# A change to a kernel

A Trainium2 kernel in Tile. Each change is traced through the code before it is run; then its result is given, and at the end why.

## The inputs

From the reference program:

~~~python
D_MODEL = 1024
BATCH = 1
SEQ = 1024
DEPTH = 2
N_MIXERS = 4
DN_ALPHA = (2.0 * DEPTH) ** 0.25
DN_BETA = (8.0 * DEPTH) ** -0.25
LN_EPS = 1e-5
GDN_HEADS = 8
GDN_DK = D_MODEL // GDN_HEADS
GDN_DV = D_MODEL // GDN_HEADS
GDN_CONV = 4
GDN_CHUNK = 64
RET_HEADS = 4
RET_DK = D_MODEL // RET_HEADS
RET_DV = 2 * D_MODEL // RET_HEADS
RET_CHUNK = 128
RET_ROPE_BASE = 10000.0
GMLP_CHUNK = 128
GMLP_WIDTH = 2 * D_MODEL
GMLP_GROUPS = 8
SB_HEADS = 16
SB_DH = D_MODEL // SB_HEADS
SB_BLOCK = 128
FFN_HIDDEN = ((8 * D_MODEL // 3 + 255) // 256) * 256
FFN_CONV = 3
kernel_name = 'hybrid_interleaved_gdn_ret_gmlp_sb_trunk'
F32 = jnp.float32
_drawn_inputs = setup_inputs
def setup_inputs(seed: int = 0) -> dict:
    key = jax.random.key(seed)
    ks = jax.random.split(key, 32)
    D, F = D_MODEL, FFN_HIDDEN
    def nrm(i, shape, scale):
        return jax.random.normal(ks[i], shape, F32) * scale
    gdn_qkv = 2 * GDN_HEADS * GDN_DK + GDN_HEADS * GDN_DV
    gdn_in = gdn_qkv + GDN_HEADS * GDN_DV + 2 * GDN_HEADS
    ret_in = 2 * RET_HEADS * RET_DK + 2 * RET_HEADS * RET_DV
    a_vals = jax.random.uniform(ks[14], (GDN_HEADS,), F32, 1.0, 16.0)
    dt = jnp.exp(jax.random.uniform(ks[15], (GDN_HEADS,), F32, math.log(1e-3), math.log(1e-1)))
    return {
        'x': nrm(0, (BATCH, SEQ, D), 1.0),
        'c': nrm(1, (BATCH, D), 1.0),
        'cond_w': nrm(2, (D, D), D ** -0.5),
        'cond_b': nrm(3, (D,), 0.01),
        'ada_w': nrm(4, (DEPTH, D, 6 * D), 0.1 * D ** -0.5),
        'ada_b': nrm(5, (DEPTH, 6 * D), 0.01),
        'ln_g': 1.0 + nrm(6, (DEPTH, 2, D), 0.02),
        'ln_b': nrm(7, (DEPTH, 2, D), 0.02),
        'ffn_up': nrm(8, (DEPTH, D, 2 * F), D ** -0.5),
        'ffn_conv_w': nrm(9, (DEPTH, FFN_CONV, F), FFN_CONV ** -0.5),
        'ffn_conv_b': nrm(10, (DEPTH, F), 0.01),
        'ffn_down': nrm(11, (DEPTH, F, D), DN_BETA * F ** -0.5),
        'gdn_w_in': nrm(12, (D, gdn_in), D ** -0.5),
        'gdn_conv_w': nrm(13, (GDN_CONV, gdn_qkv), GDN_CONV ** -0.5),
        'gdn_a_log': jnp.log(a_vals),
        'gdn_dt_bias': dt + jnp.log(-jnp.expm1(-dt)),
        'gdn_norm_w': 1.0 + nrm(16, (GDN_DV,), 0.02),
        'gdn_w_out': nrm(17, (GDN_HEADS * GDN_DV, D), DN_BETA * (GDN_HEADS * GDN_DV) ** -0.5),
        'ret_w_in': nrm(18, (D, ret_in), D ** -0.5),
        'ret_w_out': nrm(19, (RET_HEADS * RET_DV, D), DN_BETA * (RET_HEADS * RET_DV) ** -0.5),
        'gmlp_w_in': nrm(20, (D, 2 * GMLP_WIDTH), D ** -0.5),
        'gmlp_ln_g': 1.0 + nrm(21, (GMLP_WIDTH,), 0.02),
        'gmlp_ln_b': nrm(22, (GMLP_WIDTH,), 0.02),
        'gmlp_w_s': nrm(23, (GMLP_GROUPS, GMLP_CHUNK, GMLP_CHUNK), GMLP_CHUNK ** -0.5),
        'gmlp_b_s': 1.0 + nrm(24, (GMLP_GROUPS, GMLP_CHUNK), 0.01),
        'gmlp_w_out': nrm(25, (GMLP_WIDTH, D), DN_BETA * GMLP_WIDTH ** -0.5),
        'sb_w_in': nrm(26, (D, 3 * D), D ** -0.5),
        'sb_w_out': nrm(27, (D, D), DN_BETA * D ** -0.5),
    }
def setup_inputs(seed=0):
    import zlib
    import numpy as np
    out = dict(_drawn_inputs(seed))
    spreads = {}
    factors = {'cond_b': 32.393, 'ada_b': 4.77, 'ffn_conv_b': 8.0, 'gdn_norm_w': 22.961}
    for name, (base, spread) in spreads.items():
        noise = np.random.default_rng([zlib.crc32(name.encode()), seed]).standard_normal(out[name].shape)
        drawn = base * np.exp(spread * noise) if base else spread * noise
        out[name] = __import__('jax').numpy.asarray(drawn.astype(out[name].dtype))
    for name, factor in factors.items():
        out[name] = (out[name] * factor).astype(out[name].dtype)
    return out
~~~

## The kernel

This version passes the check below. Parts that the changes do not touch are left out, as marked.

~~~python
import math
from contextlib import ExitStack, nullcontext
import numpy as np
import concourse.bass as bass
from concourse import mybir
from concourse._compat import with_exitstack
F32 = mybir.dt.float32
F32R = mybir.dt.float32r
AF = mybir.ActivationFunctionType
ALU = mybir.AluOpType
AX = mybir.AxisListType
P = 128
D = 1024
S = 1024
KT = D // P
HALF = 512
NCH = S // P
GH = 8
RH = 4
F = 2816
NF = F // P
HP = 3000
ABLK = ("11", "12", "22", "S1", "S2", "S3", "S4")
ALPHA = 4.0 ** 0.25
BAL = {"r11": 0, "r12": 0, "r22": 0, "rS1": 0, "rS2": 0, "rS3": 0, "rS4": 0, "rw21": 0, "rwT1": 0, "rwT2": 0, "rwT3": 0, "rwT4": 0, "rn": 0, "rh": 1, "011": 0, "012": 0, "022": 0, "0S1": 0, "0S2": 0, "0S3": 0, "0S4": 0, "0w21": 0, "0wT1": 0, "0wT2": 0, "0wT3": 0, "0wT4": 0, "0n": 1, "0h": 0, "f11": 0, "f12": 0, "f22": 0, "fS1": 0, "fS2": 0, "fS3": 0, "fS4": 0, "fw21": 0, "fwT1": 0, "fwT2": 0, "fwT3": 0, "fwT4": 0, "fn": 1, "fh": 0, "gw": 99, "gh": 0, "gn": 3, "b1": 0, "b2": 0, "b3": 0, "b4": 0, "bT": 0, "ba": 0, "rw11": 0, "rw22": 0, "0w11": 0, "0w22": 0, "fw11": 0, "fw22": 0}
LN_EPS = 1e-5
@with_exitstack
def trunk_kernel(ctx: ExitStack, tc, A):
    nc = tc.nc
    pe, act, dve, pool, sp = nc.tensor, nc.scalar, nc.vector, nc.gpsimd, nc.sync
    cp = ctx.enter_context(tc.tile_pool(name="cp", bufs=1))
    sb = ctx.enter_context(tc.tile_pool(name="sb", bufs=1))
    ps = ctx.enter_context(tc.tile_pool(name="ps", bufs=4, space=bass.MemoryType.PSUM))
    dr = ctx.enter_context(tc.tile_pool(name="dr", bufs=1, space=bass.MemoryType.DRAM))
    BUFS = {"hTa": 8, "hTb": 8, "qkv": 20, "aux": 4, "auh": 8, "lane": 4, "cv": 4, "ada": 1,
            "wr": 2, "wh": 2, "wl": 2, "t2": 3, "sm": 14, "sm2": 6, "st": 8, "s8": 6, "S": 4, "qx": 3, "fs": 1, "xT": 2}
    def tl(tag, shape, dt=F32, name=None):
        return sb.tile(shape, dt, tag=tag, name=name or tag, bufs=BUFS[tag])
    def two(tag, dt=F32, name=None):
        if tag in ("qkv", "auh"):
            return tl(tag, [P, HALF], dt, name), tl(tag, [P, HALF], dt, name)
        t = tl(tag, [P, 2, HALF], dt, name)
        return t[:, 0], t[:, 1]
    def ct(name, shape, dt=F32):
        return cp.tile(shape, dt, tag=name, name=name)
    def acc_tile():
        return ps.tile([P, HALF], F32, tag="acc", name="acc", bufs=4)
    def mm_tile():
        return ps.tile([P, HALF], F32, tag="mm", name="mm", bufs=2)
    def sc_tile():
        return ps.tile([P, HALF], F32, tag="sc", name="sc", bufs=2)
    def acc4():
        return [acc_tile(), acc_tile(), acc_tile(), acc_tile()]
    def bc(ap, n):
        return ap.unsqueeze(2).to_broadcast([ap.shape[0], ap.shape[1], n])
    def bm(ap, n):
        return ap.unsqueeze(1).to_broadcast([ap.shape[0], n, ap.shape[1]])
    def v4(ap):
        return ap.rearrange("p (c f) -> p c f", f=P)
    def flat(ap):
        return ap.rearrange("p a b -> p (a b)")
    def hs(half):
        return slice(half * HALF, (half + 1) * HALF)
    xs = [dr.tile([S, D], F32, tag=f"xs{i}", name=f"xs{i}") for i in range(3)]
    oTd = [dr.tile([GH, P, S], F32, tag="oTd0", name="oTd0")]
    def split(dst_h, dst_l, src, eng=dve):
        act.activation(dst_h, src, AF.Copy)
        eng.tensor_tensor(dst_l, src, dst_h, ALU.subtract)
    anchor = {}
    def after(key):
        return tc.issue_after(anchor[key].ins) if key in anchor else nullcontext()
    def kn(ap):
        return ap.rearrange("p (k n) -> p k n", n=P)
    def load_w(src, tags=("wh", "wl"), raw="wr", eng=dve):
        wr = tl(raw, [P, D])
        anchor["w"] = sp.dma_start(wr, src)
        wh = tl(tags[0], [P, D], F32R, name="wh")
        wl = tl(tags[1], [P, D], F32R, name="wl")
        split(wh, wl, wr, eng)
        return kn(wh), kn(wl)
    def mm3(acc, w, k, hl, first, last, mm=pe.matmul):
        wh, wl = w
        mm(acc, wl[:, k], hl[0], start=first, stop=False)
        mm(acc, wh[:, k], hl[1], start=False, stop=False)
        mm(acc, wh[:, k], hl[0], start=False, stop=last)
    bg, pend = [], []
    bg_ps = [None]
    bg_tag = ["wr"]
    def bg_step(tile=mm_tile):
        bg_ps[0] = tile
        for p in pend:
            p[0] -= 1
        while pend and (pend[0][0] <= 0 or not bg):
            pend.pop(0)[1]()
            if not bg:
                break
        if bg:
            nxt = bg.pop(0)()
            if nxt:
                pend.append(list(nxt))
    def gemm_feat(src, hT_, step=True):
        w = load_w(src)
        accs = [acc_tile() for _ in hT_]
        for a, ht in zip(accs, hT_):
            for k in range(KT):
                mm3(a, w, k, ht[k], k == 0, k == KT - 1)
        if step:
            bg_step(acc_tile)
        return accs
    cT = ct("cT", [P, KT])
# ... lines 111 to 123 left out
    def col_sum(a, tile=None):
        pt = (tile or mm_tile)()
        for j in range(4 * len(a)):
            pe.matmul(pt[:, j:j + 1], a[j // 4][:, j % 4 * P:j % 4 * P + P], ones[:, 0:1], start=True, stop=True)
        return pt
    def by_cols(banks, w, v, k):
        for j, bank in enumerate(banks):
            pe.matmul(bank[:, 0:1], w[:, j * P:(j + 1) * P], v[:, k:k + 1], start=(k == 0), stop=(k == KT - 1))
    a0 = tl("t2", [P, HALF], name="mva")
    cbank = acc4()
    for k in range(KT):
        w = two("hTa", F32, "mvw")
        for hf in range(2):
            sp.dma_start(w[hf], A["cond_w"][k * P:(k + 1) * P, hs(hf)])
# ... lines 138 to 147 left out
    def vcol(name):
        a, n = VC[name]
        return vc[:, a:a + n]
# ... lines 151 to 159 left out
    def bias_cols(i, j):
        return ada_b[:, i * 48 + j * 8:i * 48 + j * 8 + 8]
    def row_load(src, key=None, eng=sp, tag="auh"):
        t = two(tag, F32, "rowb")
        with after(key):
            for hf in range(2):
                eng.dma_start(t[hf], src[:, hs(hf)].to_broadcast([P, HALF]))
        return t
    def bg_ada(i, j, kind):
        box = {}
        def unit(nh, kp):
            wr = tl(bg_tag[0], [P, 2, HALF], name="mvw")
            c0 = j * D + nh * HALF
            sp.dma_start(wr, A["ada_w"][i, kp * 256:(kp + 1) * 256, c0:c0 + HALF].rearrange("(a p) n -> p a n", p=P))
            return 2 if bg_tag[0] == "xT" else 1, lambda: work(nh, kp, wr)
        def work(nh, kp, wr):
            if kp == 0:
                box["a"] = tl("ada", [P, HALF])
            a = box["a"]
            for kk in range(2):
                k = kp * 2 + kk
                if k == 0:
                    dve.tensor_scalar(a, wr[:, 0], e[:, 0:1], None, ALU.mult)
                else:
                    dve.scalar_tensor_tensor(a, wr[:, kk], e[:, k:k + 1], a, ALU.mult, ALU.add)
            if kp < KT // 2 - 1:
                return
            if kind == "col":
                if nh == 0:
                    vecs[i, j] = ct(f"v{i}{j}", [P, KT])
                gs = slice(4 * nh, 4 * nh + 4)
                v, b = vecs[i, j][:, gs], bias_cols(i, j)[:, gs]
                tp, pt = bg_ps[0](), tl("sm2", [P, 4], name="cs")
                for g in range(4):
                    pe.transpose(tp[:, g * P:(g + 1) * P], a[:, g * P:(g + 1) * P], ident)
                for g in range(4):
                    act.activation(a[:, g * P:(g + 1) * P], tp[:, g * P:(g + 1) * P], AF.Copy, accum_out=pt[:, g:g + 1])
                if j in (1, 2, 4):
                    dve.scalar_tensor_tensor(v, pt, 1.0, b, ALU.add, ALU.add)
                else:
                    dve.tensor_add(v, pt, b)
            else:
                if nh == 0:
                    rows[i, j] = row_load(A["ada_b"][i:i + 1, j * D:(j + 1) * D], ("x", i))
                g = rows[i, j][nh]
                pt = bg_ps[0]()
                pe.matmul(pt, ones, a, start=True, stop=True)
                dve.scalar_tensor_tensor(g, pt, 1.0, g, ALU.add, ALU.add)
        for nh in range(2):
            for kp in range(KT // 2):
                bg.append(lambda nh=nh, kp=kp: unit(nh, kp))
    def fold(i, which, ln_idx):
        sh, sc = vecs[i, 3 * which], vecs[i, 1 + 3 * which]
        g = ln_gc[:, ln_idx * 8:ln_idx * 8 + 8]
        b = ln_bc[:, ln_idx * 8:ln_idx * 8 + 8]
        scale = ct(f"fs{i}{which}", [P, KT])
        shift = ct(f"fh{i}{which}", [P, KT])
        dve.tensor_mul(scale, sc, g)
        dve.tensor_mul(shift, sc, b)
        dve.tensor_add(shift, shift, sh)
        return scale, shift
    def build_one(tag, xts, scale, shift, f, eng=dve):
        pt = mm_tile()
        for t in range(4):
            pe.transpose(pt[:, t * P:(t + 1) * P], xts[t][:, f * P:(f + 1) * P], ident)
        tmp = tl("t2", [P, HALF])
        act.activation(tmp, pt, AF.Identity, bias=shift[:, f:f + 1], scale=scale[:, f:f + 1])
        ht = two(tag, F32R, "hT")
        split(ht[0], ht[1], tmp, eng)
        return ht
    def build_hT(tag, xts, scale, shift, fr=range(KT)):
        return [build_one(tag, xts, scale, shift, f) for f in fr]
    def load_row(src, half, t, key=None, tag="lane"):
        xt = tl(tag, [P, D], name="xt")
        r0 = half * HALF + t * P
        with after(key), after("w" if key is None else None):
            sp.dma_start(xt, src[r0:r0 + P, :])
        return xt
    def mma(acc, t, a, w, first, last, mm):
        sl = slice(t * P, (t + 1) * P)
        mm(acc, a[1][:, sl], w[0], start=first, stop=False)
        mm(acc, a[0][:, sl], w[1], start=False, stop=False)
        mm(acc, a[0][:, sl], w[0], start=False, stop=last)
    def normalize(xt, mv, on_act):
        if on_act:
            dve.scalar_tensor_tensor(mv[:, 2:3], mv[:, 0:1], -1.0, mv[:, 3:4], ALU.mult, ALU.mult)
            act.activation(xt, xt, AF.Identity, bias=mv[:, 2:3], scale=mv[:, 3:4])
        else:
            dve.tensor_scalar(xt, xt, mv[:, 0:1], mv[:, 3:4], ALU.subtract, ALU.mult)
    def proj_ln(half, nk, get_hl, wsrc, xsrc, G, key=None, final=None, hooks=(), per=2, tag="lane", done=None):
        hooks = list(hooks)
        xts = []
# ... lines 252 to 257 left out
        def mmt(acc, t, hl, w, kk, first, last):
            sl = slice(t * P, (t + 1) * P)
            wh, wl = w
            ns = slice(kk * 4, kk * 4 + 4)
            pe.matmul(acc, hl[1][:, sl], wh[:, ns], start=first, stop=False)
            pe.matmul(acc, hl[0][:, sl], wl[:, ns], start=False, stop=False)
            pe.matmul(acc, hl[0][:, sl], wh[:, ns], start=False, stop=last)
        for nh in range(2):
# ... lines 266 to 286 left out
            for t in range(4):
# ... lines 288 to 294 left out
                if nh == 1:
                    xt = xts[t]
                    mv = tl("s8", [P, 4], name="mv")
                    dve.bn_aggr(mv[:, 0:2], stats[t])
                    dve.tensor_scalar(mv[:, 2:3], mv[:, 1:2], LN_EPS, None, ALU.add)
                    pool.tensor_tensor(mv[:, 3:4], mv[:, 2:3], mhalf[:, 0:1], ALU.pow)
                    if final is None:
                        normalize(xt, mv, BAL["gn"] & 1 << half)
                    else:
                        (gB, bB), dst = final
                        r0 = half * HALF + t * P
                        for h2 in range(2):
                            dve.scalar_tensor_tensor(xt[:, hs(h2)], xt[:, hs(h2)], mv[:, 0:1], gB[h2],
                                                     ALU.subtract, ALU.mult)
                            dve.scalar_tensor_tensor(xt[:, hs(h2)], xt[:, hs(h2)], mv[:, 3:4], bB[h2],
                                                     ALU.mult, ALU.add)
                            sp.dma_start(dst[r0:r0 + P, hs(h2)], xt[:, hs(h2)])
        if done:
            for k in range(nk - 4, nk):
                done(k)
        while hooks:
            hooks.pop(0)()
        return xts
    def ln_store(half, t, xts, dst, key):
        r0 = half * HALF + t * P
        anchor[key] = act.dma_start(dst[r0:r0 + P, :], xts[t])
    def gain_rows(n, key, tag="auh"):
        return [row_load(A[nm][n:n + 1, :], key, sp, tag) for nm in ("ln_g", "ln_b")]
    xg = [dr.tile([S, D], F32, tag=f"xg{i}", name=f"xg{i}") for i in range(3)]
    def bg_gain(n, src, dst):
        gb = []
        def unit(c, r):
            if r == 0:
                gb[:] = [tl("auh", [P, HALF], name="gb") for _ in range(2)]
                for t, nm in zip(gb, ("ln_g", "ln_b")):
                    sp.dma_start(t, A[nm][n:n + 1, hs(c)].to_broadcast([P, HALF]))
            x = tl("lane", [P, HALF], name="xg")
            rs = slice(r * P, r * P + P)
            sp.dma_start(x, src[rs, hs(c)])
            if r == 7:
                return gain(x, rs, c)
            return 1, lambda: gain(x, rs, c)
        def gain(x, rs, c):
            pool.tensor_tensor(x, x, gb[0], ALU.mult)
            pool.tensor_tensor(x, x, gb[1], ALU.add)
            sp.dma_start(dst[rs, hs(c)], x)
        for c in range(2):
            for r in range(8):
                bg.append(lambda c=c, r=r: unit(c, r))
    def ln_hooks(half, xts, tag, vecs2, out, dst, key, npool=0):
        def build(f):
            out.append(build_one(tag, xts, *vecs2(), f, pool if f < npool else dve))
        return ([lambda f=f: build(f) for f in range(KT)]
                + [lambda t=t: ln_store(half, t, xts, dst, key) for t in range(4)])
    def build_T(B, xts, scale, shift, tags):
        tags = dict(zip(("T1", "T2", "T3", "T4", "22"), tags))
        tags["12"] = tags["T1"]
        for nm in tags:
            B[nm] = [None] * 4
        def put(nm, k, src, eng=dve):
            t = two(tags[nm], F32R, nm)
            split(t[0], t[1], src, eng)
            B[nm][k] = t
        def load(f, tag):
            pt = mm_tile()
            for t in range(4):
                pe.transpose(pt[:, t * P:(t + 1) * P], xts[t][:, f * P:(f + 1) * P], ident)
            tmp = tl(tag, [P, HALF], name="bt")
            act.activation(tmp, pt, AF.Identity, bias=shift[:, f:f + 1], scale=scale[:, f:f + 1])
            return tmp
        raw = []
        for k, tg in enumerate((("qkv", "qkv"), ("qkv", "qkv"), ("t2", "t2"), ("t2", "ada"))):
            b12, b22 = load(k, tg[0]), load(4 + k, tg[1])
            put("12", k, b12, pool if BAL["b3"] & 1 << k else dve)
# ... lines 369 to 372 left out
        def whole(b, k):
            pt = mm_tile()
            for i, x in enumerate(B[b][k]):
                pe.matmul(pt, one, x, start=(i == 0), stop=(i == 1))
            return pt
        def rest():
            for k in range(4):
                t1, b22 = raw[k]
                x11 = whole("11", k)
                dve.tensor_sub(b22, b22, t1)
                put("T3", k, b22, pool if BAL["b3"] & 1 << k else dve)
                dve.tensor_add(b22, b22, x11)
                put("T2", k, b22, pool if BAL["bT"] & 1 << k else dve)
                dve.tensor_sub(t1, t1, x11)
                put("T1", k, t1, pool if BAL["b1"] & 1 << k else dve)
                dve.tensor_sub(b22, whole("21", k), b22)
                put("T4", k, b22)
# ... lines 390 to 412 left out
        for half in range(2):
# ... lines 414 to 433 left out
    def load_first(n):
        ti = first[n]
        src = A["gdn_wab"] if ti is None else A["gdn_wqkv"][ti]
        ws.append(load_w(src, ("wh", "wl") if n < 2 else ("aux", "aux"), "hTa"))
    def mod_loads(g):
        w = mw[g] = [tl("hTb" if g < 2 else "qkv", [P, HALF] if g > 1 else [P, 2, HALF], name="mvw") for _ in range(4 if g < 2 else 8)]
        for j, t in enumerate(w):
            sp.dma_start(t, A["ada0"][g][:, 2 * j:2 * j + 2] if g < 2 else A["ada0"][g][:, j])
# ... lines 442 to 464 left out
    xT = {}
    def turn(half, f):
        pt = mm_tile()
        for t in range(4):
            pe.transpose(pt[:, t * P:(t + 1) * P], xt[half][t][f // 4][:, f % 4 * P:(f % 4 + 1) * P], ident)
        return pt
    def hold(half, fs):
        for f in fs:
            if half == 0 and f > 3:
                if f % 2 == 0:
                    xT["w"] = tl("wr", [P, 2, HALF], name="xT")
                t = xT["w"][:, f % 2]
            else:
                t = tl("auh" if half else "xT", [P, HALF], name="xT")
            act.activation(t, turn(half, f), AF.Copy)
            xT[half, f] = t
    def first_k(half, f):
        src = xT[half, f] if (half, f) in xT else turn(half, f)
        tmp = tl("t2", [P, HALF])
        act.activation(tmp, src, AF.Identity, bias=sh1[:, f:f + 1], scale=sc1[:, f:f + 1])
        ht = two(("hTa", "hTb")[half], F32R, "hT")
        split(ht[0], ht[1], tmp)
        hT[half].append(ht)
        if accs[half] is None:
            accs[half] = [sc_tile(), sc_tile()] if half else acc4()
        for n, acc in enumerate(accs[half]):
            mm3(acc, ws[n], f, ht, f == 0, f == KT - 1)
    xt = [[tl("lane", [P, 2, HALF], name="xt") for _ in range(4)], [[None, None] for _ in range(4)]]
    xt[0] = [(t[:, 0], t[:, 1]) for t in xt[0]]
    def load_x(half, c):
        for t in range(4):
            if half:
                xt[1][t][c] = tl("auh", [P, HALF], name="xt")
            r0 = half * HALF + t * P
            sp.dma_start(xt[half][t][c], xin[r0:r0 + P, hs(c)])
# ... lines 500 to 531 left out
    def first_out(n, half, acc):
        ti = first[n]
        if ti is None:
            t = tl("cv", [P, 516], name="ab")
            act.activation(t[:, 0:HALF], acc, AF.Copy)
            abh.append(t)
            return
        if half == 0:
            feats[ti] = two("qkv", F32, "qkv")
        prevs[ti] = conv_half(ti, acc, half, feats[ti], prevs.get(ti))
    for half in range(2):
# ... lines 543 to 546 left out
    def c64(name, dt=F32):
        return ct(name, [P, NCH, GH], dt)
    U, DT, R, St = {}, {}, {}, {}
    cj, ir = {}, {}
    RTX = {}
# ... lines 552 to 554 left out
    def pq(inst, cost):
        if pin[0] is not None:
            tc.add_manual_dep(inst.ins, pin[0].name,
                              mybir.DependencyInfo(mybir.DependencyClass.NoSync, mybir.DependencyReason.DATA),
                              reason="issue order")
        pin[0] = inst.ins
        clk[0] += cost
    def pm(out, lhsT, rhs, start=True, stop=True, cost=0.216):
        pq(pe.matmul(out, lhsT, rhs, start=start, stop=stop), cost)
    def ptr(out, src):
        pq(pe.transpose(out, src, ident), 0.109)
    def after_ev(*names):
        return ("ev", names)
    def emit(name, lat=0.0):
        events[name] = clk[0] + lat
# ... lines 570 to 604 left out
    def fx(ti, n):
        return feats[ti][n // 4][:, n % 4 * P:(n % 4 + 1) * P]
    def q4s(q4):
        return slice(q4 * 4, (q4 + 1) * 4)
    free = {"qkv": 20 - 2 * (len(first) - 1), "lane": 4, "aux": 4, "auh": 8, "t2": 3}
    def take(tag, n):
        while free[tag] < n:
            yield lambda: free[tag] >= n
        free[tag] -= n
    def give(tag, n):
        free[tag] += n
# ... lines 616 to 646 left out
    Ld = dr.tile([GH, P, S], F32, tag="Ld", name="Ld")
    mneg = ct("mneg", [P, P])
    dve.tensor_scalar(mneg, m_incl, 1e30, -1e30, ALU.mult, ALU.add)
    def decay(h):
        for q4 in range(2):
            yield from take("t2", 2)
            gm = [tl("t2", [P, 4, P], F32R, name="gm") for _ in range(2)]
            for t, g in zip(gm, (gh64, gl64)):
                pool.tensor_tensor(t, bm(m_incl, 4), bc(g[:, q4s(q4), h], P), ALU.mult)
            yield LAT["gm"]
            pt = mm_tile()
            pm(pt, m_lowr, gm[1], start=True, stop=False)
            pm(pt, m_lowr, gm[0], start=False, stop=True)
            dve.tensor_tensor(U[h][:, q4s(q4)], v4(pt), bm(mneg, 4), ALU.add)
            give("t2", 2)
    def t_path(p):
# ... lines 663 to 665 left out
        X = tl("lane", [P, 32, 32], name="X")
# ... lines 667 to 705 left out
        Y = tl("lane", [P, 32, 32], name="Y")
        dve.transpose(flat(Y), flat(X))
        T = tl("lane", [P, 32, 32], name="T")
# ... lines 709 to 718 left out
        RX = tl("lane", [P, 32, 32], name="RX")
        dve.transpose(flat(RX), flat(T))
        TP = tl("lane", [P, 32, 32], name="TP")
        act.activation(TP, T.rearrange("p i j -> p j i"), AF.Copy)
        TX = tl("lane", [P, 32, 32], name="TX")
# ... lines 724 to 728 left out
    def rx(h, n):
        return R[h][n // 4][:, n % 4 * P:n % 4 * P + P]
    def dx_(h, n):
        return DT[h, n // 4][:, n % 4 * P:n % 4 * P + P]
    def t_chain(p):
        heads = pairs[p]
        yield after_ev(("T", p), ("Dt", p - 1))
        RX, TX = RTX[p]
# ... lines 737 to 844 left out
            tiles = [tl("auh", [P, HALF], name="DT") for _ in range(2)]
# ... lines 846 to 858 left out
    def vrx(h, n):
        return fx(2 * GH + h, n)
# ... lines 861 to 939 left out
    zd = dr.tile([GH, P, S], F32, tag="zd", name="zd")
    def ssq_late(ti):
        yield LAT["ssq"]
        ssq_tile(ti, ptr)
        emit(("f", ti), 1.0)
# ... lines 945 to 982 left out
    LAT = {"kk": 3.05, "ld": 1.14, "g1": 17.30, "gm": 2.50, "mm": 1.81, "T": 4.98, "X": 3.38, "fs": 1.3, "T0": 5.00, "t1": 1.65, "t2": 2.35, "t3": 1.34, "D": 2.67, "s1": 1.60, "s2": 1.22, "s3": 1.26, "tail": 12.31, "ssq": 9.30, "fv": 2.85}
# ... lines 984 to 988 left out
    K, V = GH, 2 * GH
# ... lines 990 to 1021 left out
    def out_hl(raws):
        done = {}
        def get(half, k):
            hl = done.pop((half, k), None)
            if hl is None:
                hl = two("hTb", F32R, "hl")
                split(hl[0], hl[1], raws[k][half])
                if len(raws) == GH:
                    done[half, k] = hl
            return hl
        return get
    def c_of(q, a, b):
        if b is None:
            return a
        dve.tensor_tensor(b, a, b, ALU.add)
        return b
    def strassen(hT0, xts, scale, shift, items, tags=("hTb", "hTb", "qkv", "qkv", "aux"), direct=False):
        B = {"11": hT0[:4], "21": hT0[4:]}
        nblk = [0]
        nacc = [0]
        def mm_on(*a, **kw):
            return pe.matmul(*a, skip_group_check=True, **kw)
        held = {}
        def side(n, s):
            out = []
            for u in items[n][:2]:
                w = held.pop(u.offset, None) or load_w(u)
                if n == 0 and s == 0:
                    held[u.offset] = w
                X = acc_tile()
                for i, b in enumerate((("11", "21"), ("12", "22"))[s]):
                    for k in range(4):
                        mm3(X, w, k + 4 * i, B[b][k], i == 0 and k == 0, i == 1 and k == 3)
                out.append(X)
            return out
        ahead, sinks = {}, {}
        for n in (1, 0):
            X = side(n, 0)
# ... lines 1060 to 1068 left out
        def block(src):
            n = nblk[0]
            nblk[0] += 1
            t = tl(("wh", "wl")[n % 2], [P, 2, HALF], F32R, name="wb")
            split(t[:, 0], t[:, 1], src)
            return kn(t[:, 0]), kn(t[:, 1])
        def prod(src, b, onto=None):
            w = block(src)
            if onto is None:
                nacc[0] += 1
                acc = (acc_tile, acc_tile, sc_tile)[nacc[0] % 3]()
            else:
                acc = onto
            for k in range(4):
                mm3(acc, w, k, B[b][k], onto is None and k == 0, k == 3, mm_on if onto is not None else pe.matmul)
            return acc
        def psub(x, y, op=ALU.subtract):
            t = mm_tile()
            dve.tensor_tensor(t, x, y, op)
            return t
        def wino(n, sink):
# ... lines 1090 to 1094 left out
            def copy_of(X, tag="cv"):
                t = tl(tag, [P, 516] if tag == "cv" else [P, HALF], name="pc")[:, 0:HALF]
                act.activation(t, X, AF.Copy)
                return t
            X = prod(a11, "11")
# ... lines 1100 to 1103 left out
            Z = prod(s1, "T1")
# ... lines 1105 to 1108 left out
            s3 = psub(a11, a21)
            prod(s4, "22", Z)
            sink(1, Z, u2)
            bg_step()
            prod(s3, "T3", X)
            u3 = copy_of(X, "t2")
            sink(3, X, z5)
            sink(2, prod(a22, "T4"), u3)
            bg_step()
        bg_tag[0] = "lane"
        for n in range(2):
            if not direct:
                sinks[n] = items[n][2]()
                for i in range(2):
                    sinks[n](2 * i, ahead[n][i], None)
            X = side(n, 1)
            for i in range(2):
                sinks[n](2 * i + 1, X[i], None)
            if n == 0:
# ... lines 1128 to 1133 left out
                items[n][3]()
        bg_tag[0] = "wr"
        return B
    def ablk_of(src, tag="cv"):
        def ablk(nm, j):
            raw = tl(tag, [P, 516 if tag == "cv" else HALF], name="ar")[:, 0:HALF]
            anchor["w"] = anchor["a"] = sp.dma_start(raw, src[j, ABLK.index(nm)])
            return raw
        return ablk
    def proj_gen(nj, ablk, wsrc, slots, xsrc, G, final, ln_next, tag, ltags, dst, key, mm=pe.matmul, gate=None, gain=None):
        bal = {nm: BAL[ltags[4] + nm] for nm in ABLK + ("w11", "w21", "w22", "wT1", "wT2", "wT3", "wT4", "n", "h")}
        pa = [tl("aux", [P, 2, HALF], name="pa") for _ in range(4)]
        p1 = [pa[t // 2][:, t % 2] for t in range(4)]
        p5 = [pa[2 + t // 2][:, t % 2] for t in range(4)]
        u2 = []
        box = {}
        C, X, R = {}, {}, {}
        def keep(which, j):
            t = slots[which]
            if t == "qkv":
                return tl(t, [P, HALF], name="Bw")
            if j % 2 == 0:
                box[which] = tl(t, [P, 2, HALF], name="Bw")
            return box[which][:, j % 2]
        src = {"11": "11", "21": "21", "T1": "12", "T2": "22", "T3": "11", "T4": "21"}
        def load_b(bn, j):
            if bn not in src:
                return
            if bn == "11":
                t = C[j] = keep("c", j)
            elif bn == "T2":
                t = X[j] = keep("x", j)
            else:
                t = R[bn, j] = tl("qkv", [P, HALF], name="Br")
            m = src[bn]
            anchor["w"] = sp.dma_start(t, wsrc[(m[1] == "2") * 1, j][:, hs((m[0] == "2") * 1)])
        def bblk(bn, j):
            if bn in ("11", "22"):
# ... lines 1172 to 1184 left out
        def ops(an, bn, j, early):
            ra, rb = ablk(an, j), bblk(bn, j)
            n = nst[0]
            nst[0] += 1
            last = an == "22"
            at = ltags[0] if last and j >= nj - ltags[3] else ("wl", "hTb", "wr")[n % 3] if early else ("wl", "wr")[n % 2]
            wt = ltags[1] if last and j >= nj - ltags[2] else ("wh", "hTb", "hTb")[n % 3] if early else "wh"
            a = two(at, F32R, "ab")
            split(a[0], a[1], ra, pool if j < bal[an] else dve)
            w = two(wt, F32R, "bb")
            split(w[0], w[1], rb, pool if j < bal["w" + bn] else dve)
            return a, w
        xts = [[], []]
        stats = [[], []]
        grows = gain_rows(gain[0], key) if gain else None
        def gain_half(n):
            hf, rs = n // 4, slice(HALF + n % 4 * P, HALF + (n % 4 + 1) * P)
            x = tl("xT", [P, HALF], name="xg")
            with after("w"):
                sp.dma_start(x, gain[1][rs, hs(hf)])
            for r, op in zip(grows, (ALU.mult, ALU.add)):
                pool.tensor_tensor(x, x, r[hf], op)
            pool.dma_start(xsrc[rs, hs(hf)], x)
        def xload(half, t):
            xt = load_row(xsrc if half or not gain else gain[1], half, t)
            if half == 0 and gain:
                for r, op in zip(grows, (ALU.mult, ALU.add)):
                    for hf in range(2):
                        dve.tensor_tensor(xt[:, hs(hf)], xt[:, hs(hf)], r[hf], op)
            xts[half].append(xt)
            stats[half].append(tl("st", [P, 2, 6]))
        def finish(half, t, nh, c):
            dve.tensor_tensor(c, c, G[nh], ALU.mult)
            xv = xts[half][t][:, hs(nh)]
            dve.scalar_tensor_tensor(xv, xv, ALPHA, c, ALU.mult, ALU.add)
            dve.bn_stats(stats[half][t][:, nh], xv)
        def norm(half, t):
            xt = xts[half][t]
            mv = tl("s8", [P, 4], name="mv")
            dve.bn_aggr(mv[:, 0:2], stats[half][t])
            dve.tensor_scalar(mv[:, 2:3], mv[:, 1:2], LN_EPS, None, ALU.add)
            pool.tensor_tensor(mv[:, 3:4], mv[:, 2:3], mhalf[:, 0:1], ALU.pow)
            if final is None:
                normalize(xt, mv, bal["n"] & 1 << half)
            else:
                (gB, bB), out = final
                r0 = half * HALF + t * P
                dve.scalar_tensor_tensor(mv[:, 2:3], mv[:, 0:1], -1.0, mv[:, 3:4], ALU.mult, ALU.mult)
                lo, hi = xt[:, hs(0)], xt[:, hs(1)]
                act.activation(hi, hi, AF.Identity, bias=mv[:, 2:3], scale=mv[:, 3:4])
                dve.scalar_tensor_tensor(lo, lo, mv[:, 0:1], gB[0], ALU.subtract, ALU.mult)
# ... lines 1236 to 1241 left out
        def f1(t, acc):
            act.activation(p1[t], acc, AF.Copy)
        def f2(t, acc):
            if gate:
                c = tl("qkv", [P, HALF], name="c")
                dve.tensor_add(c, acc, p1[t])
                c11.append(c)
                return
            dve.tensor_add(p1[t], acc, p1[t])
            later.append(lambda: finish(0, t, 0, p1[t]))
            later.append(lambda: norm(0, t))
        def f5(t, acc):
            act.activation(p5[t], acc, AF.Copy)
        def f6(t, acc):
            u2.append(tl("cv", [P, 516], name="u2")[:, 0:HALF])
            if gate:
                dve.tensor_add(u2[t], acc, p1[t])
            else:
                act.activation(u2[t], acc, AF.Copy)
        def f3(t, acc):
            dve.tensor_add(u2[t], acc, u2[t])
            later.append(lambda: finish(0, t, 1, u2[t]))
            if gate:
                later.append(lambda: norm(0, t))
        def f7(t, acc):
            act.activation(u2[t], acc, AF.Copy)
            later.append(lambda: dve.tensor_add(p5[t], u2[t], p5[t]))
            if gate:
                later.append(lambda: dve.tensor_add(p5[t], p5[t], p1[t]))
            later.append(lambda: finish(1, t, 1, p5[t]))
        def f4(t, acc):
            if gate:
                dve.tensor_add(acc, acc, p1[t])
            finish(1, t, 0, acc)
            norm(1, t)
        outs = []
        prods = [("11", "11", f1, 0, True), ("12", "21", f2, 1, True), ("S1", "T1", f5, 1, True),
                 ("S2", "T2", f6, 0, bool(gate)), ("S4", "22", f3, 1, False), ("S3", "T3", f7, 0, False),
                 ("22", "T4", f4, 0, False)]
        if not gate:
            prods.insert(4, prods.pop(1))
        banks = [None, None]
        def mm_on(*args, **kw):
            return pe.matmul(*args, skip_group_check=True, **kw)
        def pm_on(*args, **kw):
            pq(mm_on(*args, **kw), 0.216)
        steps = [(q[1], j) for q in prods for j in range(nj)]
        ahead = 3
        for st in steps[:ahead]:
            load_b(*st)
        hooks = []
        for p, (an, bn, fin, side, fresh) in enumerate(prods):
            if gate and p < 2 or banks[side] is None:
                banks[side] = acc4() if gate and p < 2 or side == 0 else [sc_tile(), sc_tile(), mm_tile(), mm_tile()]
                if gate and p == 1:
                    banks[0] = banks[1]
                    banks[1] = None
            accs = banks[0] if gate and p == 1 else banks[side]
            tail = []
            depth = ltags[3] if p == 6 else 2
            for j in range(nj):
                if gate and p < 2:
                    yield gate(j)
                    yield from take("qkv", 2)
                    give("qkv", 2)
                a, w = ops(an, bn, j, not gate and p < (7 if final else 5))
                with after("a"):
                    for st in steps[p * nj + j + ahead:p * nj + j + ahead + 1]:
                        load_b(*st)
                if gain and p in (3, 4) and j % 2 == 0 and j < 8:
                    gain_half((p - 3) * 4 + j // 2)
                if gain and p == 2 and j % 2 == 0 and j < 8:
                    xload(0, j // 2)
                if p == 2 and j < 4 and gate:
                    xload(0, j)
                    finish(0, j, 0, c11[j])
                if j >= nj - depth:
                    tail.append((j, a, w))
                else:
                    for t in range(4):
                        mma(accs[t], t, a, w, fresh and j == 0, False, mm if p < 2 else pe.matmul if fresh else mm_on)
                        yield 0.0
                for _ in range(-(-20 // (nj - 1)) if p == 6 else 4 if p == 5 else 2):
                    if later:
                        later.pop(0)()
                if p == 5 and j > 1 and not later:
                    for _ in range(-(-16 // (nj - 2))):
                        if hooks:
                            hooks.pop(0)()
                bg_step()
            while later:
                later.pop(0)()
            if p == 5:
                while hooks:
                    hooks.pop(0)()
            if p == 6:
                pin[0] = None
            for t in range(4):
                for j, a, w in tail:
                    mma(accs[t], t, a, w, fresh and j == 0, j == nj - 1, mm if p < 2 else pm_on if p == 6 else pe.matmul if fresh else mm_on)
                fin(t, accs[t])
                yield 0.0
            if p == 1:
                yield "P2"
            if p == 4:
                hooks = [] if final else ln_hooks(0, xts[0], tag, ln_next, outs, dst, key, bal["h"])
                hooks += [lambda t=t: xload(1, t) for t in range(4)]
        if not final:
            for t in range(4):
                ln_store(1, t, xts[1], dst, key)
        return outs, xts[1]
    def proj_st(g):
        while True:
            try:
                next(g)
            except StopIteration as e:
                return e.value
    def layer_tail(i, mix, wout, xsrc, x_mid, x_out, ln_next, final):
        sc2, sh2 = fold(i, 1, 2 * i)
        if i == 0:
            hT0 = []
            get = out_hl(mix)
            G1 = rows[0, 2]
            xts = proj_ln(0, GH, get, wout, xsrc, G1, ("x", i))
            hooks = ln_hooks(0, xts, "hTa", lambda: (sc2, sh2), hT0, x_mid, ("mid", i), BAL["gh"])
            xts = proj_ln(1, GH, get, wout, xsrc, G1, ("x", i), hooks=hooks)
            hooks = ln_hooks(1, xts, "hTa", lambda: (sc2, sh2), [], x_mid, ("mid", i))
            for h in hooks[KT:]:
                h()
        else:
            mix.append((sc2, sh2))
            hT0, xts = proj_st(mix[0])
        bg_ada(i, 5, "row")
        if i == 0:
            for j in (1, 0, 4, 3):
                bg_ada(1, j, "col")
        cw = vcol(f"ffn_conv{i}")
        cb = vcol(f"ffn_convb{i}")
        ad = dr.tile([NF // 2, 7, P, HALF], F32, tag=f"ad{i}", name=f"ad{i}")
        up = A["ffn_up"][i]
        def pair_items(fp):
            g, o = [], []
            def gate_start():
                g.extend(tl("lane", [P, D], name="g") for _ in range(2))
                def gate(q, a, b):
                    dst = g[q // 2][:, hs(q % 2)]
                    if b is None:
                        act.activation(dst, a, AF.Copy)
                    else:
                        dve.tensor_tensor(dst, a, b, ALU.add)
                return gate
            def conv():
                for q in range(4):
                    f, hf = 2 * fp + q // 2, q % 2
                    gv = g[q // 2]
                    w = cw[:, 3 * f:3 * f + 3]
                    t = tl("qkv", [P, HALF], name="o")
                    act.activation(t, gv[:, hs(hf)], AF.Copy, scale=w[:, 2:3])
                    for j in (1, 2):
                        c0 = HALF if hf else j
                        c1 = HALF * (hf + 1)
                        tv = t[:, c0 - HALF * hf:]
                        dve.scalar_tensor_tensor(tv, gv[:, c0 - j:c1 - j], w[:, 2 - j:3 - j], tv, ALU.mult, ALU.add)
                    act.activation(t, t, AF.Silu, bias=cb[:, f:f + 1])
                    o.append(t)
            def store(nm, q):
                sp.dma_start(ad[fp, ABLK.index(nm)], o[q])
            def up_start():
                seen = []
                def gated(q, a, b):
                    c = a
                    if b is not None:
                        dve.tensor_tensor(c, a, b, ALU.add)
                    dve.tensor_tensor(o[q], o[q], c, ALU.mult)
                    if q != 1:
                        store({0: "11", 2: "12", 3: "22"}[q], q)
                    seen.append(q)
                    if len(seen) == 4:
                        for d, x, y, op, nm in ((1, 1, 3, ALU.add, "S1"), (0, 1, 0, ALU.subtract, "S2"),
                                                (2, 2, 0, ALU.subtract, "S4"), (3, 3, 0, ALU.subtract, "S3")):
                            (dve if fp == 0 else pool).tensor_tensor(o[d], o[x], o[y], op)
                            store(nm, d)
                return gated
            return [(up[4 * fp], up[4 * fp + 2], gate_start, conv), (up[4 * fp + 1], up[4 * fp + 3], up_start, None)]
        strassen(hT0, xts, sc2, sh2, [it for fp in range(NF // 2) for it in pair_items(fp)])
        slots = {"c": "hTa", "x": "qkv"}
        gb2 = gain_rows(3, ("mid", i), "hTb") if final else None
        return proj_st(proj_gen(NF // 2, ablk_of(ad, "qkv"), A["ffn_down"][i], slots, xg[i + 1], rows[i, 5],
                       (gb2, x_out) if final else None, ln_next, "hTb", ("hTb", "hTa", 8, 6, "f") if final else ("qkv", "hTa", 8, 4, "0"), x_out, ("out", i), gain=(2 * i, x_mid)))
    g1 = two("auh", F32, "g1")
    for nh in range(2):
        pt = mm_tile()
        for c in range(4):
            dg = tl("S", [P, P], name="dg")
            dve.tensor_scalar(dg, ident, vecs[0, 2][:, nh * 4 + c:nh * 4 + c + 1], None, ALU.mult)
            pe.matmul(pt[:, c * P:(c + 1) * P], ones, dg, start=True, stop=True)
        act.activation(g1[nh], pt, AF.Copy)
    rows[0, 2] = g1
    raws = gate_phase(A["gdn_wz"], 0, GH, ["qkv"] * GH, zearly, kept)
    fbox = {}
    def next0():
        if not fbox:
            while bg or pend:
                bg_step()
            fbox["f"] = fold(1, 0, 1)
        return fbox["f"]
    h0, xts = layer_tail(0, raws, A["gdn_wout"], xin, xs[0], xs[1], next0, False)
    dmask = tl("lane", [P, RH * P], name="dm")
    with after(("out", 0)):
        pool.dma_start(dmask, A["dm"])
    zeta = vcol("zeta")
# ... lines 1453 to 1455 left out
    def trig(h, j):
        key = j or ("q", h)
        if key not in cs:
            cs[key] = [two("auh", F32, "trig") for _ in range(2)]
            for i, t in enumerate(cs[key]):
                for hf in range(2):
                    sp.dma_start(t[hf], (A["trig"][i] if j else A["trigq"][h, i])[:, hs(hf)])
        return cs[key]
    qd = dr.tile([2, RH, 2, P, S], F32, tag="qd", name="qd")
    gd = dr.tile([16, P, S], F32, tag="gd", name="gd")
    od = dr.tile([8, 7, P, HALF], F32, tag="od", name="od")
# ... lines 1467 to 1469 left out
            def sink(q, a, b):
                c[q] = c_of(q, a, b)
                hf = q % 2
                if hf not in c or hf + 2 not in c:
                    return
                x1, x2 = c[hf], c[hf + 2]
                cos, sin = trig(h, j)
                m = tl("lane", [P, 2, HALF], name="rm")
                dve.tensor_mul(m[:, 0], x2, sin[hf])
                dve.tensor_mul(m[:, 1], x1, sin[hf])
                dve.tensor_mul(x1, x1, cos[hf])
                dve.tensor_mul(x2, x2, cos[hf])
                dve.tensor_sub(x1, x1, m[:, 0])
                dve.tensor_add(x2, x2, m[:, 1])
                for d, x in enumerate((x1, x2)):
                    act.dma_start(qd[j, h, d][:, hs(hf)], x)
# ... lines 1486 to 1488 left out
    def gate_item(u):
        def start():
            def sink(q, a, b):
                c = c_of(q, a, b) if b is not None else tl("cv", [P, 516], name="sg")[:, 0:HALF]
                act.activation(c, a if b is None else c, AF.Silu)
                act.dma_start(gd[u + q // 2][:, hs(q % 2)], c)
            return sink
        return A["ret_wg"][u], A["ret_wg"][u + 1], start, None
# ... lines 1497 to 1501 left out
    B = strassen(h0, xts, sc_r, sh_r, [gate_item(0), gate_item(2)] + mixed, ("hTa", "aux", "qkv", "qkv", "hTa"), True)
# ... lines 1503 to 1614 left out
        def pair_view(t):
            return t.rearrange("p (j a f) -> p a j f", a=2, f=P)
        def blk(nm):
            return od[2 * h:2 * h + 2, ABLK.index(nm), :, s4].rearrange("j p t -> p j t")
# ... lines 1619 to 1633 left out
    def load_qk(h, j):
        out = []
        for hf in range(2):
            t = two(("aux", "auh")[j], F32, "qk")
            for d in range(2):
                sp.dma_start(t[d], qd[j, h, d][:, hs(hf)])
            out.append(t)
        return out
    RL = {"v": 2.57, "q": 5.9, "f": 3.35, "p": 0.55, "c": 2.75, "b": 3.21, "o": 4.42}
# ... lines 1643 to 1649 left out
        slots = {"c": "hTb", "x": "hTb"}
# ... lines 1651 to 1664 left out
_PARTS = [("cond_b", 8), ("ada_b", 96), ("ln_g", 32), ("ln_b", 32), ("gdn_conv", 96), ("norm_w", 1),
          ("ffn_conv0", 3 * NF), ("ffn_conv1", 3 * NF), ("ffn_convb0", NF), ("ffn_convb1", NF), ("zeta", RH)]
VC = {}
# ... lines 1668 to 1672 left out
def _units(w):
    k, n = w.shape
    return w.reshape(k // P, P, n // P, P).transpose(2, 1, 0, 3).reshape(n // P, P, (k // P) * P)
def _kunits(w):
    k, n = w.shape
    return w.reshape(k // 256, 2, P, n // HALF, HALF).transpose(3, 0, 2, 1, 4).reshape(n // HALF, k // 256, P, 1024)
def _cols(v):
    return v.reshape(-1, P).T
def _constants():
# ... lines 1682 to 1696 left out
    c["trigq"] = (tr[None] * np.tile(xi, (1, S // P))[:, None, None, :]).astype(f)
# ... lines 1698 to 1737 left out
def kernel(**inputs):
# ... lines 1739 to 1743 left out
    for name, a in _layout({k: np.asarray(v) for k, v in inputs.items()}).items():
        a = np.ascontiguousarray(a)
        arrays[f"in_{name}"] = a
        A[name] = nc.dram_tensor(f"in_{name}", a.shape, mybir.dt.from_np(a.dtype), kind="ExternalInput").ap()
    A["out"] = nc.dram_tensor("out_0_dram", (S, D), F32, kind="ExternalOutput").ap()
# ... lines 1749 to 1753 left out
~~~

## The check

Each version is built for the chip and then run in the instruction-level simulator with its race detector on. The run must end, and the outputs must be finite and agree with the reference within bounds. A version can fail by a data race, a semaphore race, a deadlock, NaN or inf, wrong values, a read of memory that it has not written, or a refusal by the build. The simulator fills memory that was never written with NaN and refuses most reads of bytes that still belong to an earlier tile. Tile gives a tile its slot at its first write; tiles of one tag take their slots in the order in which the code first writes them, while other ready work may be reordered; a deadlock over slots is found when the kernel is built. The race detector takes semaphore waits and drains, with what follows from them, as order. Queue order serves between TensorE's matmuls and transposes, except in the row-tile case below; on another engine it does not order a compute instruction's write after an earlier compute instruction's read, whatever the distance. It also counts as data races, when nothing orders them, two engines on one PSUM bank and 32-partition quadrant, reads included; two matmuls from different row tiles of one tiling mode into one bank and quadrant; and two Pool instructions in which different Q7 cores both read or both write the same 16 partitions, the cores being counted from each operand's start partition. A wait on an engine's compute instruction covers its earlier compute instructions. Most reads of SBUF or PSUM bytes last written under another tensor's name are refused, padding included.

## Change 1, to the kernel above

~~~diff
--- before.py
+++ after.py
@@ -321,14 +321,14 @@
     def gain_rows(n, key, tag="auh"):
         return [row_load(A[nm][n:n + 1, :], key, sp, tag) for nm in ("ln_g", "ln_b")]
     xg = [dr.tile([S, D], F32, tag=f"xg{i}", name=f"xg{i}") for i in range(3)]
-    def bg_gain(n, src, dst):
+    def bg_gain(n, src, dst, tag="lane"):
         gb = []
         def unit(c, r):
             if r == 0:
                 gb[:] = [tl("auh", [P, HALF], name="gb") for _ in range(2)]
                 for t, nm in zip(gb, ("ln_g", "ln_b")):
                     sp.dma_start(t, A[nm][n:n + 1, hs(c)].to_broadcast([P, HALF]))
-            x = tl("lane", [P, HALF], name="xg")
+            x = tl(tag, [P, HALF], name="xg")
             rs = slice(r * P, r * P + P)
             sp.dma_start(x, src[rs, hs(c)])
             if r == 7:
@@ -337,7 +337,7 @@
         def gain(x, rs, c):
             pool.tensor_tensor(x, x, gb[0], ALU.mult)
             pool.tensor_tensor(x, x, gb[1], ALU.add)
-            sp.dma_start(dst[rs, hs(c)], x)
+            (sp if tag == "lane" else pool).dma_start(dst[rs, hs(c)], x)
         for c in range(2):
             for r in range(8):
                 bg.append(lambda c=c, r=r: unit(c, r))
@@ -1140,7 +1140,7 @@
             anchor["w"] = anchor["a"] = sp.dma_start(raw, src[j, ABLK.index(nm)])
             return raw
         return ablk
-    def proj_gen(nj, ablk, wsrc, slots, xsrc, G, final, ln_next, tag, ltags, dst, key, mm=pe.matmul, gate=None, gain=None):
+    def proj_gen(nj, ablk, wsrc, slots, xsrc, G, final, ln_next, tag, ltags, dst, key, mm=pe.matmul, gate=None):
         bal = {nm: BAL[ltags[4] + nm] for nm in ABLK + ("w11", "w21", "w22", "wT1", "wT2", "wT3", "wT4", "n", "h")}
         pa = [tl("aux", [P, 2, HALF], name="pa") for _ in range(4)]
         p1 = [pa[t // 2][:, t % 2] for t in range(4)]
@@ -1196,22 +1196,8 @@
             return a, w
         xts = [[], []]
         stats = [[], []]
-        grows = gain_rows(gain[0], key) if gain else None
-        def gain_half(n):
-            hf, rs = n // 4, slice(HALF + n % 4 * P, HALF + (n % 4 + 1) * P)
-            x = tl("xT", [P, HALF], name="xg")
-            with after("w"):
-                sp.dma_start(x, gain[1][rs, hs(hf)])
-            for r, op in zip(grows, (ALU.mult, ALU.add)):
-                pool.tensor_tensor(x, x, r[hf], op)
-            pool.dma_start(xsrc[rs, hs(hf)], x)
         def xload(half, t):
-            xt = load_row(xsrc if half or not gain else gain[1], half, t)
-            if half == 0 and gain:
-                for r, op in zip(grows, (ALU.mult, ALU.add)):
-                    for hf in range(2):
-                        dve.tensor_tensor(xt[:, hs(hf)], xt[:, hs(hf)], r[hf], op)
-            xts[half].append(xt)
+            xts[half].append(load_row(xsrc, half, t))
             stats[half].append(tl("st", [P, 2, 6]))
         def finish(half, t, nh, c):
             dve.tensor_tensor(c, c, G[nh], ALU.mult)
@@ -1308,9 +1294,7 @@
                 with after("a"):
                     for st in steps[p * nj + j + ahead:p * nj + j + ahead + 1]:
                         load_b(*st)
-                if gain and p in (3, 4) and j % 2 == 0 and j < 8:
-                    gain_half((p - 3) * 4 + j // 2)
-                if gain and p == 2 and j % 2 == 0 and j < 8:
+                if not gate and p == 2 and j % 2 == 0 and j < 8:
                     xload(0, j // 2)
                 if p == 2 and j < 4 and gate:
                     xload(0, j)
@@ -1372,6 +1356,7 @@
             mix.append((sc2, sh2))
             hT0, xts = proj_st(mix[0])
         bg_ada(i, 5, "row")
+        bg_gain(2 * i, x_mid, xg[i + 1], "xT")
         if i == 0:
             for j in (1, 0, 4, 3):
                 bg_ada(1, j, "col")
@@ -1427,7 +1412,7 @@
         slots = {"c": "hTa", "x": "qkv"}
         gb2 = gain_rows(3, ("mid", i), "hTb") if final else None
         return proj_st(proj_gen(NF // 2, ablk_of(ad, "qkv"), A["ffn_down"][i], slots, xg[i + 1], rows[i, 5],
-                       (gb2, x_out) if final else None, ln_next, "hTb", ("hTb", "hTa", 8, 6, "f") if final else ("qkv", "hTa", 8, 4, "0"), x_out, ("out", i), gain=(2 * i, x_mid)))
+                       (gb2, x_out) if final else None, ln_next, "hTb", ("hTb", "hTa", 8, 6, "f") if final else ("qkv", "hTa", 8, 4, "0"), x_out, ("out", i)))
     g1 = two("auh", F32, "g1")
     for nh in range(2):
         pt = mm_tile()
~~~

### Trace

1. The diff, hunk by hunk.
   - `bg_gain` gains `tag="lane"`. Its `x` tile takes that tag, and the store goes on `pool` when the tag is not "lane".
   - `proj_gen` loses its `gain` argument.
   - `grows` (four "auh" tiles), `gain_half` ("xT" tiles, Pool multiplies, Pool stores) and the DVE gain in `xload` go. `xload` now reads `xsrc` for both halves.
   - The per-step `gain_half` calls go. The p == 2 `xload` is now under `not gate`.
   - `layer_tail` queues `bg_gain(2 * i, x_mid, xg[i + 1], "xT")` after `bg_ada(i, 5, "row")`.
   - The final call drops `gain=`.

2. Does `bg_gain` write all that `xload` now reads? `c` is 0 or 1 and `r` is 0..7, giving rows 0-127 through 896-1023 and columns 0-511 and 512-1023. That is the whole [1024, 1024] of `xg[i + 1]`, written under its own name. The removed code wrote rows 512-1023 only and scaled the first half in SBUF. The arithmetic is unchanged: x times `ln_g` plus `ln_b`, row index 2i. Values agree.

3. Are the sources written first? For i = 0, `for h in hooks[KT:]: h()` and the earlier hooks run `ln_store` into `x_mid` before the queueing. For i = 1, `proj_st(mix[0])` ends with `ln_store(1, t, ...)`, and the first-half stores are hooks drained at p == 5. Both precede the first unit. These are Tile DRAM tiles, so the reads wait for the stores.

4. Does the Pool store race with the Pool gain or with `xload`? `pool.tensor_tensor(x, x, gb[1], ALU.add)` is followed by `pool.dma_start(dst[rs, hs(c)], x)`. A DMA reads what an engine wrote, and Tile tracks the tile and inserts the wait. The Pool operands all start at partition 0, so core k keeps partitions 16k..16k+15. `x`, `gb[0]` and `gb[1]` are SBUF fp32, legal for Pool; the transfer has no cast or transpose. `xload` on `sp` waits for the completion of the stores to the same DRAM tile.

5. Does the lazily bound `gb` change under a pending gain? Trip r = 0 loads and returns `1, lambda`. At the next step `p[0]` becomes 0, its gain runs, and r = 1 loads. At r = 7 the gain of r = 6 runs first, then `if r == 7` runs its own at once, leaving nothing pending. At c = 1, r = 0, `gb[:]` is replaced with no older gain outstanding. It closes.

6. Slots of "xT": 2 buffers. In code order, the gain and store of tile r come before the first write of tile r + 1, so one is live at a time and a second can overlap. If the preceding row units also used "xT" (delay 2), unit 6's work is popped before x0 is loaded, leaving unit 7 and x0: two. It closes.

7. Slots of "auh": 8 buffers. `rows[i, 5]` holds 2 until the end of `proj_gen`; `gb` takes 2 per c, so at most 6. The removed `grows` took 4 beside the same 2. The printed strassen tags hold no "auh". It closes.

8. Are the gain units issued before `xload(0, 0)`? Layer 1 queues 8 + 16 = 24 units. There are 22 items; items 0 and 1 go through `side`, and 20 are left for `wino`, which prints two `bg_step()` calls: 40 steps if its left-out call site runs once per item. Another 22 steps come in p = 0 and 1 of `proj_gen`. Thus all 24 units and the last pending gain are done before p == 2, j = 0. In layer 0 the row and gain units stand ahead of the columns, so the same holds. G = `rows[i, 5]` exists after 8 units.

9. What is pushed back in layer 0? The queue is 8 + 16 + 32 = 56 units instead of 40. Columns j = 1, 0, 4, 3 come last. With exactly 40 steps in strassen, 16 units (j = 4 and 3) reach `proj_gen`. p = 0 gives 11 steps, so nh 0, kp 3 of j = 3 is loaded at p = 1, j = 0 and worked at p = 1, j = 1. That work takes `bg_ps[0]()`, an `mm_tile`.

10. Is an `mm` bank free there? From p = 1, `[sc_tile(), sc_tile(), mm_tile(), mm_tile()]` holds both `mm` slots. With the reordered `prods` (11, S1, S2, S4, 12, S3, 22), side 1 ends at p = 4. A column finishing in p = 1..4 would wait with its single "ada" slot, two later units would hold both "wr" slots, and `ops` also uses "wr": a cycle. This needs strassen to take fewer than about 52 steps.

11. How many steps does strassen take? Two calls per `wino` are printed, but parts of `wino`, the loop that calls it and the early part of strassen are left out. `bg_tag[0] = "lane"` before the two-item loop sets the tag of the column and row loads that run from there in strassen, without settling the count. A third call per item would give 60, enough for 56 units. `next0` drains leftovers only from p == 5. The deciding lines are left out; the printed ones establish neither the cycle nor its absence. This remains the main doubt.

12. Removed waits: `gain_half` was ordered by `after("w")`, an issue-order edge only. Data order for `xg` rests on the DRAM tile tracking in step 4. No wait that others need goes with it.

13. Weighing: coverage, order, legality and the "xT" and "auh" slots close. The riskiest new access is the first `xload(0, 0)` of `xg[i + 1]`, closed by the queue order with `bg_gain` directly after `bg_ada(i, 5, "row")`. The rival forecast is a slot deadlock in layer 0 from delayed column units, which depends on an unseen step count. The forecast leans to a pass.

Verdict before the run: it passes the check (chance of passing: 62 in 100).

### Result

The version deadlocked.

~~~text
DeadlockException: Deadlock detected!
Tile trig_13578 (needed by I-13582, InstDMACopy from kernel.py::1447) is waiting for a slot of tag 'auh' of pool 'sb' (bufs=8); all of that tag's slots are held by rowb_7920, rowb_7921, trig_13417, trig_13418, trig_13419, trig_13420, trig_13576, trig_13577.
Tile mvw_17251 (needed by I-17252, InstDMACopy from kernel.py::173) is waiting for a slot of tag 'xT' of pool 'sb' (bufs=2); all of that tag's slots are held by mvw_17135, mvw_17180.
Tile ab_11370 (needed by I-11371, InstActivation from kernel.py::67) is waiting for a slot of tag 'wl' of pool 'sb' (bufs=2); all of that tag's slots are held by ab_11227, ab_11313.
Tile bb_11373 (needed by I-11374, InstActivation from kernel.py::67) is waiting for a slot of tag 'wh' of pool 'sb' (bufs=2); all of that tag's slots are held by bb_11230, bb_11316.
Tile ada_11192 (needed by I-11193, InstTensorScalarPtr from kernel.py::182) is waiting for a slot of tag 'ada' (without tag= or offset=, a tile's tag is its name) of pool 'sb' (bufs=1); all of that tag's slots are held by ada_11052.
Tile mm_11156 (needed by I-11158, InstMatmult from kernel.py::194) is waiting for a slot of tag 'mm' (without tag= or offset=, a tile's tag is its name) of pool 'ps' (bufs=2); all of that tag's slots are held by mm_11101, mm_11102.
Tile ab_11200 (needed by I-11201, InstActivation from kernel.py::67) is waiting for a slot of tag 'wr' of pool 'sb' (bufs=2); all of that tag's slots are held by mvw_11167, mvw_11195.
Tile bb_11412 (needed by I-11413, InstActivation from kernel.py::67) is waiting for a slot of tag 'hTb' of pool 'sb' (bufs=8); all of that tag's slots are held by ab_11254, ab_11336, ab_11409, bb_11203, bb_11257, bb_11293, bb_11339, bb_11362.
[cut]
~~~

## Trying a fix

Step 10 found this: `mm_11156` waits behind `mm_11101` and `mm_11102`, `ada_11192` behind `ada_11052`, and `ab_11200` behind `mvw_11167` and `mvw_11195`. The message is cut. Columns must regain their place ahead of the gains, which need no PSUM; no other printed queueing puts gains before columns.

~~~diff
--- before.py
+++ after.py
@@ -1357,8 +1357,8 @@
             hT0, xts = proj_st(mix[0])
         bg_ada(i, 5, "row")
-        bg_gain(2 * i, x_mid, xg[i + 1], "xT")
         if i == 0:
             for j in (1, 0, 4, 3):
                 bg_ada(1, j, "col")
+        bg_gain(2 * i, x_mid, xg[i + 1], "xT")
         cw = vcol(f"ffn_conv{i}")
         cb = vcol(f"ffn_convb{i}")
~~~

Row and column units take the first 40 places again, as in the passing kernel. With 40 steps in `strassen`, likely but unseen, the 16 gain units use the 11 steps of p = 0 and five of p = 1, before `xload(0, 0)`. They take only "xT" and "auh" slots, which have room. The remaining risk is a second fault in layer 1 or in the Pool stores, hidden until now. Chance of passing: 79 in 100.

The patched version passed the check.

The pass bears out the order: with the columns back in their old places the cycle is gone, though the run was not on a chip. The patch cures the fault for the check and keeps the change. "Columns must regain their place" is too strong: a separate queue for the gains might also serve. The 40 steps rest on left-out lines. The gains give up their early place and likely run into `proj_gen`.

## Why change 1 failed

A background unit must not wait for a PSUM slot inside a loop that holds every slot of that tag for an accumulation whose operands need slots that the units stalled behind it hold. The rule follows from the code's slot counts and the message. Before the change 8 row and 32 column units matched the likely 40 steps of `strassen`, so the last column was worked by p = 0, with "mm" still free.

On a chip. The build stops while the instructions are being ordered, so no program exists and nothing reaches a chip.

The trace in hindsight. Steps 9 and 10 described this cycle. Step 11 set it aside: "A third call per item would give 60, enough for 56 units." That third call was supposed, not printed. Step 8 had already counted the two printed `bg_step()` calls over 20 items as 40, and the old queue of 8 + 32 units matches that. Taking the printed count at its word would have made the deadlock the forecast.

Step 10's threshold is too loose. Two units must follow the stalled column to hold both "wr" slots, so that column is unit 52 at the latest, worked at step 53; p = 1 begins at step S + 12 for S steps in `strassen`, so the cycle needs S of at most 41, not "fewer than about 52". Step 10 said that `ops` uses "wr" but not when; with 40 steps, testing n % 3 would have shown n = 14 taking it two trips after the stalled column. The patched version keeps the same banks, tags and 56 units; the order protects it, since the gain units that now come last take no PSUM.

To carry over. When a change puts units ahead of others in a background queue that is stepped once per loop trip, recount the trip at which each later unit runs, and check the PSUM tag it takes against the banks held at that trip.
